# A change to a kernel

A Trainium2 kernel in Tile. Each change is traced through the code before it is run; then its result is given, and at the end why.

## The inputs

From the reference program:

~~~python
D_MODEL = 1024
BATCH = 1
SEQ = 1024
DEPTH = 1
CONV_WIDTH = D_MODEL
CONV_SIZE = 31
SSM_WIDTH = D_MODEL // 2
SSM_GROUP = 16
SSM_GROUPS = SSM_WIDTH // SSM_GROUP
SSM_STATE = 64
DT_MIN = 0.001
DT_MAX = 0.1
RMS_EPS = 1e-6
LN_EPS = 1e-5
IN_SPLITS = (2 * CONV_WIDTH, CONV_WIDTH, SSM_WIDTH, SSM_WIDTH, D_MODEL, D_MODEL)
IN_WIDTH = sum(IN_SPLITS)
IN_OFFSETS = [int(v) for v in np.cumsum(IN_SPLITS)[:-1]]
kernel_name = "hybrid_conformer_conv_s5_gated_block"
_drawn_inputs = setup_inputs
def setup_inputs(seed: int = 0) -> dict:
    key = jax.random.key(seed)
    ks = jax.random.split(key, 24)
    f32 = jnp.float32
    nrm = lambda k, shape, scale: jax.random.normal(k, shape, f32) * scale
    L, G, P, H = DEPTH, SSM_GROUPS, SSM_STATE, SSM_GROUP
    n = jnp.arange(P, dtype=f32)
    log_dt = (jnp.log(DT_MIN) + jax.random.uniform(ks[11], (L, G), f32)
              * (jnp.log(DT_MAX) - jnp.log(DT_MIN)))
    return {
        "x": jax.random.normal(ks[0], (BATCH, SEQ, D_MODEL), f32),
        "pre_norm_gain": 1.0 + nrm(ks[1], (L, D_MODEL), 0.05),
        "w_in": nrm(ks[2], (L, D_MODEL, IN_WIDTH), D_MODEL ** -0.5),
        "conv_w": nrm(ks[3], (L, CONV_SIZE, CONV_WIDTH), CONV_SIZE ** -0.5),
        "conv_b": nrm(ks[4], (L, CONV_WIDTH), 0.02),
        "conv_ln_gain": 1.0 + nrm(ks[5], (L, CONV_WIDTH), 0.05),
        "conv_ln_bias": nrm(ks[6], (L, CONV_WIDTH), 0.02),
        "w_conv_out": nrm(ks[7], (L, CONV_WIDTH, D_MODEL), CONV_WIDTH ** -0.5),
        "ssm_lambda_re": -0.5 + nrm(ks[8], (L, G, P), 0.01),
        "ssm_lambda_im": jnp.pi * n + nrm(ks[9], (L, G, P), 0.01),
        "ssm_log_dt": log_dt,
        "ssm_b_re": nrm(ks[12], (L, G, P, H), (2.0 * H) ** -0.5),
        "ssm_b_im": nrm(ks[13], (L, G, P, H), (2.0 * H) ** -0.5),
        "ssm_c_re": nrm(ks[14], (L, G, H, P), (2.0 * P) ** -0.5),
        "ssm_c_im": nrm(ks[15], (L, G, H, P), (2.0 * P) ** -0.5),
        "ssm_d": nrm(ks[16], (L, G, H), 1.0),
        "w_ssm_glu": nrm(ks[17], (L, SSM_WIDTH, SSM_WIDTH), SSM_WIDTH ** -0.5),
        "b_ssm_glu": nrm(ks[18], (L, SSM_WIDTH), 0.02),
        "w_ssm_out": nrm(ks[19], (L, SSM_WIDTH, D_MODEL), SSM_WIDTH ** -0.5),
        "w_out": nrm(ks[20], (L, D_MODEL, D_MODEL), D_MODEL ** -0.5),
        "post_norm_gain": 1.0 + nrm(ks[21], (L, D_MODEL), 0.05),
    }
def setup_inputs(seed=0):
    import zlib
    import numpy as np
    out = dict(_drawn_inputs(seed))
    spreads = {}
    factors = {'conv_ln_bias': 4.297,
     'ssm_lambda_re': 8.0,
     'ssm_b_re': 3.612,
     'ssm_b_im': 3.635,
     'ssm_c_re': 3.617,
     'ssm_c_im': 3.573,
     'b_ssm_glu': 8.0}
    for name, (base, spread) in spreads.items():
        noise = np.random.default_rng([zlib.crc32(name.encode()), seed]).standard_normal(out[name].shape)
        drawn = base * np.exp(spread * noise) if base else spread * noise
        out[name] = __import__('jax').numpy.asarray(drawn.astype(out[name].dtype))
    for name, factor in factors.items():
        out[name] = (out[name] * factor).astype(out[name].dtype)
    return out
~~~

## The kernel

This version passes the check below.

~~~python
import math
from contextlib import ExitStack
import concourse.bass as bass
import concourse.tile as tile
from concourse import mybir
from concourse._compat import with_exitstack
F32 = mybir.dt.float32
F32R = mybir.dt.float32r
AF = mybir.ActivationFunctionType
ALU = mybir.AluOpType
RMS_EPS = 1e-6
LN_EPS = 1e-5
MAGIC = 12582912.0
E_F32 = 2.7182817459106445
E_FIX = 1.0 - math.log(E_F32)
I2PI = 1.0 / (2.0 * math.pi)
TWO_PI = 6.283185
def _round12(v):
    m, e = math.frexp(v)
    return math.ldexp(round(m * 4096.0) / 4096.0, e)
C1 = _round12(I2PI)
C2 = _round12(I2PI - C1)
C3 = I2PI - C1 - C2
M_CA, M_CB, M_ZC, M_US, M_ZS, M_GC, M_GS = 0, 8, 16, 24, 28, 32, 40
@with_exitstack
def tile_hybrid_block(
    ctx: ExitStack,
    tc: tile.TileContext,
    x: bass.AP,
    xt: bass.AP,
    w_us: bass.AP,
    w_in: bass.AP,
    w_co: bass.AP,
    w_glu: bass.AP,
    w_so: bass.AP,
    w_out: bass.AP,
    pre_g: bass.AP,
    post_g: bass.AP,
    conv_w: bass.AP,
    chan: bass.AP,
    bglu: bass.AP,
    lam: bass.AP,
    bmat: bass.AP,
    cmat: bass.AP,
    dmat: bass.AP,
    ident_in: bass.AP,
    cst_in: bass.AP,
    iota_in: bass.AP,
    out: bass.AP,
):
    nc = tc.nc
    V, A, G, PE = nc.vector, nc.scalar, nc.gpsimd, nc.tensor
    const = ctx.enter_context(tc.tile_pool(name="const", bufs=1))
    small = ctx.enter_context(tc.tile_pool(name="small", bufs=3))
    xpool = ctx.enter_context(tc.tile_pool(name="xpool", bufs=2))
    tp = ctx.enter_context(tc.tile_pool(name="tp", bufs=NT))
    wp = ctx.enter_context(tc.tile_pool(name="wp", bufs=2))
    ep = ctx.enter_context(tc.tile_pool(name="ep", bufs=2))
    ps = ctx.enter_context(tc.tile_pool(name="ps", bufs=2, space=bass.MemoryType.PSUM))
    gb_scr = nc.dram_tensor("gb_scratch", (8, 128, 1024), F32, kind="Internal").ap()
    zc_scr = nc.dram_tensor("zc_scratch", (8, 128, 1024), F32, kind="Internal").ap()
    us_scr = nc.dram_tensor("us_scratch", (4, 128, 1024), F32, kind="Internal").ap()
    ys_scr = nc.dram_tensor("ys_scratch", (4, 128, 1024), F32, kind="Internal").ap()
    gc_scr = nc.dram_tensor("gc_scratch", (8, 128, 1024), F32, kind="Internal").ap()
    def T(name, dt=F32):
        return tp.tile([128, 1024], dt, tag="T", name=name)
    def PS(name, tag):
        return ps.tile([128, 1024], F32, tag=tag, name=name)
    def f32(t):
        return t.bitcast(F32)
    ident = const.tile([128, 128], F32, name="ident")
    cst = const.tile([128, 4], F32, name="cst")
    chn = const.tile([128, 3, 8], F32, name="chn")
    bgl = const.tile([128, 4], F32, name="bgl")
    cw = const.tile([128, 8, 32], F32, name="cw")
    hs = const.tile([128, 8, 16], F32, name="hs")
    nb1 = const.tile([128, 8], F32, name="nb1")
    b2 = const.tile([128, 8], F32, name="b2")
    mhalf = const.tile([128, 8], F32, name="mhalf")
    halfpi = const.tile([128, 1], F32, name="halfpi")
    iota = const.tile([128, 128], F32, name="iota")
    gcol = const.tile([128, 8], F32, name="gcol")
    lamt = const.tile([128, 3, 32], F32, name="lamt")
    sgn = cst[:, 0:1]
    nsgn = cst[:, 1:2]
    nsgn2pi = cst[:, 2:3]
    xv = x.rearrange("(n t) d -> t n d", t=8)
    ov = out.rearrange("(n t) d -> t n d", t=8)
    V.memset(mhalf, -0.5)
    V.memset(halfpi, math.pi / 2)
    scrap = small.tile([128, 1], F32, tag="scrap", name="scrap", bufs=1)
    A.activation(out=scrap, in_=halfpi, func=AF.Copy)
    xraw = {}
    def load_xt(k):
        xraw[k] = T(f"xt{k}")
        nc.sync.dma_start(out=xraw[k], in_=xt[k])
    wus, wusr = {}, {}
    def us_weights(k2, parts=1):
        wusr[k2] = wp.tile([128, 1024], F32, tag="wraw", name=f"wusr{k2}", bufs=WRAW)
        n = 768 // parts
        nc.sync.dma_start(out=wusr[k2][:, 0:n], in_=w_us[k2][:, 0:n])
    def us_weights_rest(k2):
        nc.sync.dma_start(out=wusr[k2][:, 384:768], in_=w_us[k2][:, 384:768])
    def us_split(k2, part, parts):
        if part == 0:
            wus[k2] = (wp.tile([128, 1024], F32R, tag="wh", name=f"wush{k2}", bufs=WHL),
                       wp.tile([128, 1024], F32R, tag="wl", name=f"wusl{k2}", bufs=WHL))
        h, l = wus[k2]
        n = 768 // parts
        s = slice(part * n, (part + 1) * n)
        A.activation(out=h[:, s], in_=wusr[k2][:, s], func=AF.Copy)
        V.tensor_tensor(out=l[:, s], in0=wusr[k2][:, s], in1=f32(h[:, s]), op=ALU.subtract)
        clk.fg(0.95 / parts)
    xh = xpool.tile([128, 8, 1024], F32R, tag="X", name="xh")
    xl = xpool.tile([128, 8, 1024], F32R, tag="X", name="xl")
    ssq8 = const.tile([128, 8], F32, name="ssq8")
    r8t = const.tile([128, 8], F32, name="r8t")
    def x_raw(k):
        A.activation(out=xh[:, k, :], in_=xraw[k], func=AF.Copy, scale=gcol[:, k:k + 1])
        V.scalar_tensor_tensor(out=xl[:, k, :], in0=xraw[k], scalar=gcol[:, k:k + 1], in1=f32(xh[:, k, :]),
                               op0=ALU.mult, op1=ALU.subtract)
        clk.fg(1.28)
    xin = {}
    def load_x(t):
        xin[t] = T(f"xin{t}")
        nc.sync.dma_start(out=xin[t], in_=xv[t])
    def x_square(t):
        xi = xin.pop(t)
        A.activation(out=xi, in_=xi, func=AF.Square, accum_out=ssq8[:, t:t + 1])
    def x_rms():
        G.tensor_scalar(out=ssq8, in0=ssq8, scalar1=1.0 / 1024, scalar2=RMS_EPS, op0=ALU.mult, op1=ALU.add)
        G.tensor_tensor(out=r8t, in0=ssq8, in1=mhalf, op=ALU.pow)
    def x_spread(rb):
        for t in range(8):
            PE.transpose(rb[:, t * 128:(t + 1) * 128], r8t[:, t:t + 1].to_broadcast([128, 128]), ident)
        rbc = T("rbc")
        A.activation(out=rbc, in_=rb, func=AF.Copy)
        return rbc
    def x_scale(k, rbc):
        V.scalar_tensor_tensor(out=xraw[k], in0=xraw[k], scalar=gcol[:, k:k + 1], in1=rbc, op0=ALU.mult, op1=ALU.mult)
        clk.fg(1.28)
    def x_norm(k):
        xn = xraw.pop(k)
        A.activation(out=xh[:, k, :], in_=xn, func=AF.Copy)
        V.tensor_tensor(out=xl[:, k, :], in0=xn, in1=f32(xh[:, k, :]), op=ALU.subtract)
        clk.fg(1.2)
    usU = {}
    usT = {}
    def us_copy(m, p):
        usT[m] = T(f"usT{m}")
        A.activation(out=usT[m], in_=p, func=AF.Copy)
    def us_out(m, rbc):
        u = usT.pop(m)
        V.tensor_tensor(out=u, in0=u, in1=rbc, op=ALU.mult)
        clk.fg(1.2)
        nc.sync.dma_start(out=us_scr[m], in_=u)
    def us_in(m):
        usU[m] = T(f"U{m}")
        src = us_scr[m].rearrange("(g h) (t n) -> t h g n", g=8, t=8)
        for t in range(8):
            nc.sync.dma_start(out=usU[m][16 * (7 - t):16 * (8 - t)].rearrange("p (g n) -> p g n", g=8), in_=src[t])
    def sp(name, shape=(128, 32)):
        return const.tile(list(shape), F32, name=name)
    def s5_params(P):
        cnt, scount = [0], [0]
        spar = T("spar")
        def st(name):
            scount[0] += 1
            return spar[:, scount[0] * 32 - 32:scount[0] * 32]
        def nt():
            cnt[0] += 1
            return small.tile([128, 32], F32, tag=f"sp{cnt[0] % 12}", name=f"spt{cnt[0]}", bufs=1)
        def tt(o, a, b, op):
            V.tensor_tensor(out=o, in0=a, in1=b, op=op)
            return o
        ebase2 = st("ebase")
        V.memset(ebase2, E_F32)
        def exp(o, a):
            r = nt()
            for i in range(4):
                g_ = slice(i * 8, i * 8 + 8)
                G.tensor_tensor(out=r[:, g_], in0=ebase2[:, g_], in1=a[:, g_], op=ALU.pow)
                yield 0.0, 1.6
            t = nt()
            V.scalar_tensor_tensor(out=t, in0=a, scalar=E_FIX, in1=r, op0=ALU.mult, op1=ALU.mult)
            tt(o, r, t, ALU.add)
        ldt, lr, li = lamt[:, 0, :], lamt[:, 1, :], lamt[:, 2, :]
        yield 0.1, 0
        dt, mag = st("dt"), st("mag")
        yield from exp(dt, ldt)
        lrdt = tt(nt(), lr, dt, ALU.mult)
        yield from exp(mag, lrdt)
        th = tt(st("theta"), li, dt, ALU.mult)
        thh_r = const.tile([128, 32], F32R, name="thh")
        V.tensor_copy(thh_r, th)
        thh = f32(thh_r)
        thl = tt(st("thl"), th, thh, ALU.subtract)
        f = st("turnf")
        s = st("turns")
        p1 = nt()
        V.tensor_scalar(out=p1, in0=thh, scalar1=C1, scalar2=None, op0=ALU.mult)
        def rnd(o, a):
            V.tensor_scalar(out=o, in0=a, scalar1=MAGIC, scalar2=MAGIC, op0=ALU.add, op1=ALU.subtract)
            return o
        k1 = rnd(nt(), p1)
        tt(f, p1, k1, ALU.subtract)
        q2 = nt()
        V.tensor_scalar(out=q2, in0=thl, scalar1=C1, scalar2=None, op0=ALU.mult)
        V.scalar_tensor_tensor(out=s, in0=thh, scalar=C2, in1=q2, op0=ALU.mult, op1=ALU.add)
        q3 = nt()
        V.tensor_scalar(out=q3, in0=thh, scalar1=C3, scalar2=None, op0=ALU.mult)
        q4 = nt()
        V.scalar_tensor_tensor(out=q4, in0=thl, scalar=C2, in1=q3, op0=ALU.mult, op1=ALU.add)
        tt(s, s, q4, ALU.add)
        yield 1.5, 0
        k2 = rnd(nt(), s)
        tt(s, s, k2, ALU.subtract)
        ph = tt(nt(), f, s, ALU.add)
        k3 = rnd(nt(), ph)
        tt(f, f, k3, ALU.subtract)
        ph = tt(st("phi"), f, s, ALU.add)
        phh_r = const.tile([128, 32], F32R, name="phh")
        V.tensor_copy(phh_r, ph)
        phh = f32(phh_r)
        phl = tt(nt(), f, phh, ALU.subtract)
        phl = tt(nt(), phl, s, ALU.add)
        t8 = nt()
        V.tensor_scalar(out=t8, in0=phh, scalar1=8.0, scalar2=None, op0=ALU.mult)
        k4 = rnd(nt(), t8)
        tauh = tt(sp("tauh"), t8, k4, ALU.subtract)
        taul = sp("taul")
        V.tensor_scalar(out=taul, in0=phl, scalar1=8.0, scalar2=None, op0=ALU.mult)
        sn = st("sn")
        A.activation(out=sn, in_=ph, func=AF.Sin, scale=TWO_PI)
        ab = st("abphi")
        A.activation(out=ab, in_=ph, func=AF.Abs)
        cs = st("cs")
        A.activation(out=cs, in_=ab, func=AF.Sin, scale=-TWO_PI, bias=halfpi)
        yield 1.6, 1.5
        PR = const.tile([128, 9, 32], F32, name="PR")
        PI = const.tile([128, 9, 32], F32, name="PI")
        sPI = const.tile([128, 9, 32], F32, name="sPI")
        nPR = const.tile([128, 9, 32], F32, name="nPR")
        V.memset(PR[:, 0, :], 1.0)
        V.memset(PI[:, 0, :], 0.0)
        ar = tt(PR[:, 1, :], mag, cs, ALU.mult)
        ai = tt(PI[:, 1, :], mag, sn, ALU.mult)
        ta = small.tile([128, 4, 32], F32, tag="pta", name="pta", bufs=1)
        tb = small.tile([128, 4, 32], F32, tag="ptb", name="ptb", bufs=1)
        def cmul(lo, n, by):
            br = PR[:, by:by + 1, :].to_broadcast([128, n, 32])
            bi = PI[:, by:by + 1, :].to_broadcast([128, n, 32])
            xr, xi = PR[:, lo:lo + n, :], PI[:, lo:lo + n, :]
            d = slice(lo + by, lo + by + n)
            a_, b_ = ta[:, 0:n, :], tb[:, 0:n, :]
            tt(a_, xr, br, ALU.mult)
            tt(b_, xi, bi, ALU.mult)
            tt(PR[:, d, :], a_, b_, ALU.subtract)
            tt(a_, xr, bi, ALU.mult)
            tt(b_, xi, br, ALU.mult)
            tt(PI[:, d, :], a_, b_, ALU.add)
        cmul(1, 1, 1)
        yield 1.0, 0
        cmul(1, 2, 2)
        yield 0.8, 0
        cmul(1, 4, 4)
        yield 1.2, 0
        V.tensor_scalar(out=sPI, in0=PI, scalar1=sgn, scalar2=None, op0=ALU.mult)
        V.tensor_scalar(out=nPR, in0=PR, scalar1=nsgn, scalar2=None, op0=ALU.mult)
        r8 = sp("r8")
        tt(r8, mag, mag, ALU.mult)
        tt(r8, r8, r8, ALU.mult)
        tt(r8, r8, r8, ALU.mult)
        yield 1.0, 0
        am1 = nt()
        V.tensor_scalar(out=am1, in0=ar, scalar1=1.0, scalar2=None, op0=ALU.subtract)
        d1 = tt(nt(), lr, lr, ALU.mult)
        d2 = tt(nt(), li, li, ALU.mult)
        den = tt(nt(), d1, d2, ALU.add)
        rden = nt()
        V.reciprocal(out=rden, in_=den)
        n1 = tt(nt(), am1, lr, ALU.mult)
        n2 = tt(nt(), ai, li, ALU.mult)
        zr = tt(nt(), n1, n2, ALU.add)
        zr = tt(st("zr"), zr, rden, ALU.mult)
        n1 = tt(nt(), ai, lr, ALU.mult)
        n2 = tt(nt(), am1, li, ALU.mult)
        zi = tt(nt(), n1, n2, ALU.subtract)
        zi = tt(nt(), zi, rden, ALU.mult)
        sz = st("sz")
        V.tensor_scalar(out=sz, in0=zi, scalar1=sgn, scalar2=None, op0=ALU.mult)
        yield 1.5, 0
        bb = T("bb").rearrange("p (r g h) -> p r g h", r=2, g=32)
        bbar, bsw = bb[:, 0], bb[:, 1]
        tmp = T("bbtmp")
        tmp = tmp[:, 0:512].rearrange("p (g h) -> p g h", g=32)
        zrb = zr.unsqueeze(2).to_broadcast([128, 32, 16])
        szb = sz.unsqueeze(2).to_broadcast([128, 32, 16])
        tt(bbar, bmt[:, 0], zrb, ALU.mult)
        tt(tmp, bmt[:, 1], szb, ALU.mult)
        tt(bbar, bbar, tmp, ALU.add)
        yield 1.8, 0
        tt(bsw, bmt[:, 1], zrb, ALU.mult)
        tt(tmp, bmt[:, 0], szb, ALU.mult)
        yield 1.8, 0
        tt(bsw, bsw, tmp, ALU.subtract)
        P.update(PR=PR, PI=PI, sPI=sPI, nPR=nPR, r8=r8, bbar=bbar, bsw=bsw, tauh=tauh, taul=taul)
    y32 = {}
    def s5_quarter(c, P):
        g0 = c * 8
        gs = slice(g0, g0 + 8)
        def v4(t):
            return t.rearrange("p (g j h) -> p g j h", g=8, j=8)
        def v3(t):
            return t.rearrange("p (g n) -> p g n", g=8)
        def pw(t, lo):
            return t[:, lo:lo + 8, gs].rearrange("p j g -> p g j").unsqueeze(3).to_broadcast([128, 8, 8, 16])
        def bc(t):
            return t[:, gs, :].unsqueeze(2).to_broadcast([128, 8, 8, 16])
        def mul(o, x0, x1):
            V.tensor_tensor(out=o, in0=x0, in1=x1, op=ALU.mult)
        def pe(f, cost):
            for g in range(8):
                f(g, slice(g * 128, (g + 1) * 128))
            clk.now += cost
        RT = T(f"RT{c}")
        tmp = T(f"tmp{c}")
        mul(v4(RT), pw(P["PR"], 0), bc(P["bbar"]))
        yield 1.15, 0
        mul(v4(tmp), pw(P["sPI"], 0), bc(P["bsw"]))
        yield 1.15, 0
        V.tensor_tensor(out=RT, in0=RT, in1=tmp, op=ALU.add)
        yield 1.15, 2.5
        rp = PS(f"rp{c}", "aux")
        pe(lambda g, s: PE.transpose(rp[:, s], RT[:, s], ident), 0.9)
        R = T(f"R{c}")
        A.activation(out=R, in_=rp, func=AF.Copy)
        U = usU[c]
        O1 = T(f"O1_{c}")
        mul(v4(O1), pw(P["nPR"], 1), bc(cmt[:, 0]))
        yield 1.15, 0
        tmp = T(f"otmp{c}")
        mul(v4(tmp), pw(P["PI"], 1), bc(cmt[:, 1]))
        yield 1.15, 3.4
        epp = PS(f"ep{c}", "aux")
        pe(lambda g, s: PE.matmul(epp[:, s], lhsT=R[:, s], rhs=U[:, s], start=True, stop=True), 1.8)
        V.tensor_tensor(out=O1, in0=O1, in1=tmp, op=ALU.subtract)
        O0 = small.tile([128, 8, 16], F32, tag="O0", name=f"O0_{c}", bufs=1)
        V.tensor_scalar(out=O0, in0=cmt[:, 0, gs, :], scalar1=nsgn, scalar2=None, op0=ALU.mult)
        Et = T(f"Et{c}")
        A.activation(out=Et, in_=epp, func=AF.Copy)
        E2 = T(f"E2{c}")
        nc.sync.dma_start(out=E2[0:64], in_=Et[64:128])
        nc.sync.dma_start(out=E2[64:128], in_=Et[0:64])
        yield 1.3, 0
        nb = iota.unsqueeze(1).to_broadcast([128, 8, 128])
        thb = P["tauh"][:, gs].unsqueeze(2).to_broadcast([128, 8, 128])
        tlb = P["taul"][:, gs].unsqueeze(2).to_broadcast([128, 8, 128])
        ta = T(f"ta{c}")
        mul(v3(ta), nb, thb)
        yield 1.15, 2.5
        kp = PS(f"kp{c}", "aux")
        def kmm(g, s):
            lw = P["bbar"][:, g0 + g, :]
            PE.matmul(kp[0:16, g * 128:g * 128 + 16], lhsT=lw, rhs=O0[:, g, :], start=True, stop=True)
            PE.matmul(kp[0:16, g * 128 + 16:(g + 1) * 128], lhsT=lw, rhs=O1[:, g * 128:g * 128 + 112],
                      start=True, stop=True)
        pe(kmm, 1.8)
        tb = T(f"tb{c}")
        mul(v3(tb), nb, tlb)
        yield 1.15, 0
        tk = T(f"tk{c}")
        V.tensor_tensor(out=tk, in0=ta, in1=tb, op=ALU.add)
        yield 1.15, 0
        kr = T(f"kr{c}")
        krv, kpv = v3(kr[0:16]), v3(kp[0:16])
        A.activation(out=krv[:, :, 16:128], in_=kpv[:, :, 16:128], func=AF.Copy)
        V.tensor_tensor(out=krv[:, :, 0:16], in0=kpv[:, :, 0:16], in1=dmt[:, gs, :], op=ALU.add)
        Mt = T(f"Mt{c}")
        G.memset(Mt, 0.0)
        V.tensor_scalar(out=tk, in0=tk, scalar1=MAGIC, scalar2=MAGIC, op0=ALU.add, op1=ALU.subtract)
        yield 0.9, 0
        for j in range(8):
            lo = 16 * (7 - j)
            nc.sync.dma_start(out=v3(Mt)[16 * j:16 * j + 16, :, lo:128], in_=krv[:, :, 0:128 - lo])
        V.tensor_tensor(out=ta, in0=ta, in1=tk, op=ALU.subtract)
        yield 1.15, 0
        V.tensor_tensor(out=ta, in0=ta, in1=tb, op=ALU.add)
        Sn, Cs = tk, tb
        A.activation(out=Sn, in_=ta, func=AF.Sin, scale=nsgn2pi)
        A.activation(out=ta, in_=ta, func=AF.Abs)
        A.activation(out=Cs, in_=ta, func=AF.Sin, scale=-TWO_PI, bias=halfpi)
        yield 1.15, 3.2
        mul(E2, E2, Sn)
        yield 1.15, 1.5
        mul(Et, Et, Cs)
        yield 1.15, 0
        V.tensor_tensor(out=Et, in0=Et, in1=E2, op=ALU.add)
        yield 1.15, 0
        Zs = T(f"Zs{c}")
        for g in range(8):
            s = slice(g * 128, (g + 1) * 128)
            V.tensor_tensor_scan(out=Zs[:, s], data0=P["r8"][:, g0 + g:g0 + g + 1].to_broadcast([128, 128]),
                                 data1=Et[:, s], initial=0.0, op0=ALU.mult, op1=ALU.add)
        Zw = T(f"Zw{c}")
        nc.sync.dma_start(out=Zw[0:64], in_=Zs[64:128])
        nc.sync.dma_start(out=Zw[64:128], in_=Zs[0:64])
        if c < 3:
            us_in(c + 1)
        yield 1.6, 0
        mul(Et, Zs, Cs)
        yield 1.15, 3.0
        mul(Zw, Zw, Sn)
        yield 1.15, 0
        Sx = T(f"Sx{c}")
        V.memset(v3(Sx)[:, :, 0:1], 0.0)
        V.tensor_tensor(out=v3(Sx)[:, :, 1:128], in0=v3(Et)[:, :, 0:127], in1=v3(Zw)[:, :, 0:127],
                        op=ALU.subtract)
        yield 1.2, 5.3
        yp = PS(f"yp{c}", "aux")
        def ymm(g, s):
            PE.matmul(yp[:, s], lhsT=Mt[:, s], rhs=U[:, s], start=True, stop=False)
            PE.matmul(yp[:, s], lhsT=O1[:, s], rhs=Sx[:, s], start=False, stop=True)
        pe(ymm, 3.5)
        yt = T(f"yt{c}")
        A.activation(out=yt, in_=yp, func=AF.Gelu_apprx_tanh)
        nc.sync.dma_start(out=ys_scr[c], in_=yt)
        yield 0.0, 5.0
        y32[c] = T(f"y32_{c}")
        src = ys_scr[c].rearrange("(j h) (g n) -> g h j n", j=8, g=8)
        for g in range(8):
            nc.sync.dma_start(out=y32[c][16 * g:16 * g + 16].rearrange("p (j n) -> p j n", j=8), in_=src[g])
        yield 0.0, 0.1
    acc = {}
    conv_q = []
    def conv_gate(c, sg, pa):
        ext = ep.tile([128, 3, 7, 132], F32, tag="ext", name=f"ext{c}")
        V.memset(ext[:, 0:2, 3:7, 0:4], 0.0)
        V.tensor_tensor(out=ext[:, 0:2, 3:7, 4:132],
                        in0=pa.rearrange("p (i e n) -> p e i n", i=4, e=2),
                        in1=sg.rearrange("p (i e n) -> p e i n", i=4, e=2), op=ALU.mult)
        V.tensor_tensor(out=ext[:, 2, 3:7, :], in0=ext[:, 0, 3:7, :], in1=ext[:, 1, 3:7, :], op=ALU.add)
        A.activation(out=ext[:, :, 0:3, 1:132], in_=ext[:, :, 4:7, 0:131], func=AF.Copy)
        clk.fg(1.9)
        return ext
    def conv_taps(c, ext):
        acc[c] = T(f"acc{c}")
        av = acc[c].rearrange("p (i e n) -> p e i n", i=4, e=2)
        ye, yo = av[:, 0], av[:, 1]
        pp = T(f"pp{c}").rearrange("p (e i n) -> p e i n", e=2, i=4)
        p0, p1 = pp[:, 0], pp[:, 1]
        def src(e, r):
            a_, b_ = divmod(r, 4)
            return ext[:, e, 3 - b_:7 - b_, 4 - a_:132 - a_]
        A.activation(out=p0, in_=src(0, 0), func=AF.Copy, scale=cw[:, c, 0:1])
        A.activation(out=p1, in_=src(1, 0), func=AF.Identity, scale=cw[:, c, 1:2], bias=nb1[:, c:c + 1])
        A.activation(out=yo, in_=src(2, 0), func=AF.Copy, scale=hs[:, c, 0:1])
        yield 0.0, 2.2
        for r in range(1, 16):
            for e, o, w in ((0, p0, cw[:, c, 2 * r:2 * r + 1]), (1, p1, cw[:, c, 2 * r + 1:2 * r + 2]),
                            (2, yo, hs[:, c, r:r + 1])):
                if e == 1 and r == 15:
                    continue
                V.scalar_tensor_tensor(out=o, in0=src(e, r), scalar=w, in1=o, op0=ALU.mult, op1=ALU.add)
                yield 0.665, 0
        V.scalar_tensor_tensor(out=ye[:, 1:4, :], in0=p0[:, 1:4, :], scalar=b2[:, c:c + 1], in1=p1[:, 0:3, :],
                               op0=ALU.add, op1=ALU.add)
        V.scalar_tensor_tensor(out=yo, in0=p0, scalar=-1.0, in1=yo, op0=ALU.mult, op1=ALU.add)
        yield 1.2, 0
        V.scalar_tensor_tensor(out=ye[:, 0, 1:128], in0=p0[:, 0, 1:128], scalar=b2[:, c:c + 1],
                               in1=p1[:, 3, 0:127], op0=ALU.add, op1=ALU.add)
        V.tensor_scalar(out=ye[:, 0, 0:1], in0=p0[:, 0, 0:1], scalar1=chn[:, 0, c:c + 1], scalar2=None,
                        op0=ALU.add)
        V.tensor_tensor(out=yo, in0=yo, in1=p1, op=ALU.subtract)
        yield 1.1, 0
    conv_left = [8]
    def conv_chain():
        while conv_left[0]:
            if not conv_q:
                yield 0.0, 0.5
                continue
            c, e = conv_q[0]
            for v in conv_taps(c, e):
                yield v
            conv_q.pop(0)
            conv_left[0] -= 1
            clk.add(f"st{c}", ln_stat(c))
            yield 0.0, 0.0
    st8 = const.tile([128, 8, 8, 6], F32, name="st8")
    mv8 = const.tile([128, 8, 2], F32, name="mv8")
    lnr8 = const.tile([128, 2, 8], F32, name="lnr8")
    stat_left, ln_done = [8], [False]
    def ln_stat(c):
        yield 0.0, 5.0
        p = PS(f"lnp{c}", "aux")
        for t in range(8):
            PE.transpose(p[:, t * 128:(t + 1) * 128], acc[c][:, t * 128:(t + 1) * 128], ident)
        clk.now += 0.9
        yield 0.0, 2.0
        for t in range(8):
            V.bn_stats(out=st8[:, t, c, :], in_=p[:, t * 128:(t + 1) * 128])
            if t % 4 == 3:
                yield 0.9, 0.0
        stat_left[0] -= 1
        yield 0.0, 0.0
    zcr = {}
    def zload(c):
        zcr[c] = T(f"zcr{c}")
        nc.sync.dma_start(out=zcr[c], in_=zc_scr[c])
    def ln_chain():
        while stat_left[0]:
            yield 0.0, 0.5
        for t in range(8):
            V.bn_aggr(out=mv8[:, t, :], in_=st8[:, t])
        yield 1.6, 0.0
        V.tensor_scalar(out=lnr8[:, 1, :], in0=mv8[:, :, 1], scalar1=LN_EPS, scalar2=None, op0=ALU.add)
        G.tensor_tensor(out=lnr8[:, 0, :], in0=lnr8[:, 1, :], in1=mhalf, op=ALU.pow)
        yield 0.2, 2.0
        V.scalar_tensor_tensor(out=lnr8[:, 1, :], in0=mv8[:, :, 0], scalar=-1.0, in1=lnr8[:, 0, :],
                               op0=ALU.mult, op1=ALU.mult)
        yield 0.2, 0.5
        spread = [PS(f"ln{n}", "aux") for n in "rm"]
        for i, p in enumerate(spread):
            for t in range(8):
                PE.transpose(p[:, t * 128:(t + 1) * 128], lnr8[:, i, t:t + 1].to_broadcast([128, 128]), ident)
        clk.now += 1.8
        zload(0)
        zload(1)
        yield 0.0, 3.0
        def gate(c):
            V.tensor_tensor(out=acc[c], in0=acc[c], in1=zcr[c], op=ALU.mult)
            if c + 2 < 8:
                zload(c + 2)
        for c in range(8):
            V.tensor_tensor(out=acc[c], in0=spread[0], in1=acc[c], op=ALU.mult)
            V.tensor_tensor(out=acc[c], in0=spread[1], in1=acc[c], op=ALU.add)
            A.activation(out=acc[c], in_=acc[c], func=AF.Silu, scale=chn[:, 1, c:c + 1], bias=chn[:, 2, c:c + 1])
            yield 2.3, 0.0
            if c:
                gate(c - 1)
                yield 1.15, 0.0
        gate(7)
        yield 1.15, 0.0
        ln_done[0] = True
        yield 0.0, 0.0
    class Clock:
        def __init__(self):
            self.now = 0.0
            self.dve = 0.0
            self.tasks = []
        def fg(self, cost):
            self.dve = max(self.dve, self.now) + cost
        def run(self, i):
            t = self.tasks[i]
            try:
                cost, delay = next(t[0])
            except StopIteration:
                self.tasks.pop(i)
                return
            start = max(self.dve if cost else 0.0, t[1])
            if cost:
                self.dve = start + cost
            t[1] = start + cost + delay
        def tick(self, dt):
            self.now += dt
            while True:
                for i, t in enumerate(self.tasks):
                    if max(t[1], self.dve) <= self.now:
                        self.run(i)
                        break
                else:
                    return
        def add(self, name, gen):
            self.tasks.append([gen, self.now, name])
        def until(self, name, cond):
            while not cond():
                self.run([t[2] for t in self.tasks].index(name))
    clk = Clock()
    yh, yl, y2h, y2l = {}, {}, {}, {}
    raws, wt = {}, {}
    order = []
    def wsrc(kind, m):
        base = {"cb": M_CB, "ca": M_CA, "gc": M_GC, "gs": M_GS, "zc": M_ZC, "zs": M_ZS, "us": M_US}
        if kind in base:
            return w_in[base[kind] + m], 8
        return {"glu": (w_glu, 4), "so": (w_so, 4), "co": (w_co, 8), "wo": (w_out, 8)}[kind][0][m], \
            {"glu": 4, "so": 4, "co": 8, "wo": 8}[kind]
    rnext, wnext = [0], [0]
    def wload():
        if rnext[0] < len(order):
            u = order[rnext[0]]
            rnext[0] += 1
            src, kt = wsrc(*u)
            raw = wp.tile([128, 1024], F32, tag="wraw", name=f"wr_{u[0]}{u[1]}", bufs=WRAW)
            nc.sync.dma_start(out=raw[:, 0:kt * 128], in_=src)
            raws[u] = (raw, kt)
    def wsplit_h():
        if wnext[0] < len(order):
            u = order[wnext[0]]
            wnext[0] += 1
            raw, kt = raws.pop(u)
            n = kt * 128
            h = wp.tile([128, 1024], F32R, tag="wh", name=f"wh_{u[0]}{u[1]}", bufs=WHL)
            A.activation(out=h[:, 0:n], in_=raw[:, 0:n], func=AF.Copy)
            half[0] = (u, raw, h, n)
    def wsplit_l():
        if half[0]:
            u, raw, h, n = half[0]
            half[0] = None
            l = wp.tile([128, 1024], F32R, tag="wl", name=f"wl_{u[0]}{u[1]}", bufs=WHL)
            V.tensor_tensor(out=l[:, 0:n], in0=raw[:, 0:n], in1=f32(h[:, 0:n]), op=ALU.subtract)
            clk.fg(1.14 * n / 1024)
            wt[u] = (h, l)
            wload()
    half, posts = [None], []
    def post(f):
        posts.append(f)
    def flush():
        while posts:
            posts.pop(0)()
    def js(j):
        return slice(j * 512, (j + 1) * 512)
    def product(name, u, rh, rl, tag="mm"):
        p = PS(name, tag)
        h, l = wt.pop(u)
        kt = wsrc(*u)[1]
        for k in range(kt):
            ks = slice(k * 128, (k + 1) * 128)
            for lhs, rhs, st, sp_ in ((h, rh, k == 0, False), (h, rl, False, False), (l, rh, False, k == kt - 1)):
                for j in range(2):
                    PE.matmul(p[:, js(j)], lhsT=lhs[:, ks], rhs=rhs(k, j), start=st, stop=sp_)
            if kt == 4 and k == 0:
                wsplit_h()
            if k == (1 if kt == 8 else 0):
                flush()
            if kt == 8 and k == 2:
                wsplit_h()
            if k == (4 if kt == 8 else 1):
                wsplit_l()
            clk.tick(1.296)
        return p
    def proj(u, tag="mm"):
        return product(f"p{u[0]}{u[1]}", u, lambda k, j: xh[:, k, js(j)], lambda k, j: xl[:, k, js(j)], tag)
    pairs = [[("cb", c), ("ca", c)] for c in range(8)]
    fill = [("gc", m) for m in range(8)] + [("zc", m) for m in range(8)]
    zs, glu = [("zs", m) for m in range(4)], [("glu", m) for m in range(4)]
    gso = [[("gs", m), ("so", m)] for m in range(8)]
    gc, zc = fill[0:8], fill[8:16]
    seq = pairs[0] + gc[0:1] + pairs[1] + gc[1:8] + pairs[2] + zc[0:2] + pairs[3] + zc[2:4]
    seq += [("yhl", 0)] + glu + zs[0:1] + pairs[4] + zs[1:4] + [("y2", 0)] + pairs[5] + gso[0] + gso[1] + pairs[6]
    seq += gso[2] + gso[3] + pairs[7] + zc[4:6] + gso[4] + zc[6:8] + gso[5] + gso[6][0:1] + gso[7][0:1] + [("cu", 0)]
    seq += gso[6][1:2] + gso[7][1:2]
    seq += [("co", m) for m in range(8)]
    NOW = ("yhl", "y2", "cu")
    order += [("us", 3)] + [u for u in seq if u[0] not in NOW] + [("wo", k) for k in range(WHL)]
    nc.sync.dma_start(out=gcol, in_=pre_g)
    xraw[0] = T("xt0")
    nc.sync.dma_start(out=xraw[0][:, 0:512], in_=xt[0][:, 0:512])
    us_weights(0, 2)
    nc.sync.dma_start(out=xraw[0][:, 512:1024], in_=xt[0][:, 512:1024])
    load_xt(1)
    us_weights_rest(0)
    load_xt(2)
    us_weights(1)
    load_xt(3)
    nc.sync.dma_start(out=lamt, in_=lam)
    nc.sync.dma_start(out=cst, in_=cst_in)
    nc.sync.dma_start(out=ident, in_=ident_in)
    load_xt(4)
    load_xt(5)
    P5 = {}
    P5_ready, s5_done = [False], [False]
    def s5_chain():
        yield from s5_params(P5)
        for c in range(4):
            while not P5_ready[0]:
                yield 0.0, 0.5
            yield from s5_quarter(c, P5)
        yield 0.0, 5.0
        for c in range(4):
            yh[c], yl[c] = T(f"yh{c}", F32R), T(f"yl{c}", F32R)
            A.activation(out=yh[c], in_=y32[c], func=AF.Copy)
            V.tensor_tensor(out=yl[c], in0=y32[c], in1=f32(yh[c]), op=ALU.subtract)
            yield 1.15, 0
        s5_done[0] = True
        yield 0.0, 0.0
    bmt = T("bmt").rearrange("p (r g h) -> p r g h", r=2, g=32)
    cmt = T("cmt").rearrange("p (r g h) -> p r g h", r=2, g=32)
    dmt = T("dmt")[0:16, 0:512].rearrange("p (g h) -> p g h", g=32)
    clk.now = clk.dve = 0.0
    usp = {m: PS(f"usp{m}", "aux" if m == 2 else "mm") for m in range(3)}
    warm = T("warm")
    V.memset(warm[:, 0:640], 0.0)
    pw_ = PS("warm", "aux")
    for _ in range(WARM):
        PE.matmul(pw_[:, 0:512], lhsT=warm[:, 512:640], rhs=warm[:, 0:512], start=True, stop=True)
    for j in range(2):
        s = js(j)
        A.activation(out=xh[:, 0, s], in_=xraw[0][:, s], func=AF.Copy, scale=gcol[:, 0:1])
        if j == 0:
            us_split(0, 0, 2)
        V.scalar_tensor_tensor(out=xl[:, 0, s], in0=xraw[0][:, s], scalar=gcol[:, 0:1], in1=f32(xh[:, 0, s]),
                               op0=ALU.mult, op1=ALU.subtract)
    clk.fg(1.4)
    x_raw(1)
    us_split(0, 1, 2)
    rbc = None
    for k in range(8):
        if k == 0:
            us_weights(2)
            load_xt(6)
            load_xt(7)
            for t in range(3):
                load_x(t)
            clk.add('s5', s5_chain())
        if k == 1:
            us_weights(3)
            for t in range(3, 8):
                load_x(t)
        if k == 2:
            for d_, s_ in ((chn, chan), (cw, conv_w), (iota, iota_in), (bgl, bglu), (bmt, bmat), (cmt, cmat),
                           (dmt, dmat)):
                nc.sync.dma_start(out=d_, in_=s_)
        if k == 5:
            x_square(6)
            x_square(7)
        if k + 2 < 8:
            x_raw(k + 2)
            if k % 2 == 0:
                us_split(k // 2 + 1, 0, 1)
        for t in {2: (0,), 3: (1, 2, 3), 4: (4, 5)}.get(k, ()):
            x_square(t)
        if k == 5:
            x_rms()
        if k == 6:
            V.tensor_scalar(out=nb1, in0=chn[:, 0, :], scalar1=-1.0, scalar2=None, op0=ALU.mult)
            V.tensor_scalar(out=b2, in0=chn[:, 0, :], scalar1=2.0, scalar2=None, op0=ALU.mult)
            cwv = cw.rearrange("p c (r e) -> p c r e", e=2)
            V.tensor_tensor(out=hs, in0=cwv[:, :, :, 0], in1=cwv[:, :, :, 1], op=ALU.add)
            clk.fg(0.6)
        if k == 5:
            for _ in range(WRAW):
                wload()
        h, l = wus[k // 2]
        c0 = (k % 2) * 384
        kk = [slice(c0 + m * 128, c0 + m * 128 + 128) for m in range(3)]
        passes = ((h, xh), (l, xh), (h, xl))
        for n_, (m, i) in enumerate([(m, i) for i in range(3) for m in range(3)]):
            lhs, rhs = passes[i]
            steps = [(m, i, 0), (m, i, 1)]
            if k == 0:
                steps = [((2 * n_ + e) % 3, (2 * n_ + e) // 3 % 3, (2 * n_ + e) // 9) for e in range(2)]
            for m_, i_, j in steps:
                lhs, rhs = passes[i_]
                js_ = slice(j * 512, (j + 1) * 512)
                PE.matmul(usp[m_][:, js_], lhsT=lhs[:, kk[m_]], rhs=rhs[:, k, js_], start=(k == 0 and i_ == 0),
                          stop=(k == 7 and i_ == 2))
            if k == 6 and n_ == 1:
                wsplit_h()
                wsplit_l()
            if k == 6 and n_ == 6:
                rbc = x_spread(PS("rb", "aux"))
                clk.dve = max(clk.dve, clk.now + 1.5)
                for k_ in range(4):
                    x_scale(k_, rbc)
            clk.tick(0.45)
    for m in range(3):
        us_copy(m, usp[m])
    h, l = wt.pop(("us", 3))
    usp[3] = PS("usp3", "aux")
    for k in range(8):
        ks = slice(k * 128, (k + 1) * 128)
        for lhs, rhs, st, sp_ in ((h, xh, k == 0, False), (h, xl, False, False), (l, xh, False, k == 7)):
            for j in range(2):
                PE.matmul(usp[3][:, js(j)], lhsT=lhs[:, ks], rhs=rhs[:, k, js(j)], start=st, stop=sp_)
        x_norm(k)
        if k == 1:
            wsplit_h()
        if k == 2:
            wsplit_l()
        if k < 4:
            x_scale(k + 4, rbc)
        clk.tick(1.296)
    us_copy(3, usp[3])
    us_out(0, rbc)
    us_in(0)
    def us_rest():
        for m in range(1, 4):
            us_out(m, rbc)
            yield 0.0, 8.0
    P5_ready[0] = True
    clk.add('us', us_rest())
    clk.add('conv', conv_chain())
    mgh, mgl = {}, {}
    hold, sgs, gbk = {}, {}, {}
    def split(dst_h, dst_l, src):
        A.activation(out=dst_h, in_=src, func=AF.Copy)
        V.tensor_tensor(out=dst_l, in0=src, in1=f32(dst_h), op=ALU.subtract)
        clk.fg(1.15)
    def mul_y(m, t):
        V.tensor_tensor(out=y32[m], in0=y32[m], in1=t, op=ALU.mult)
        clk.fg(1.15)
    def report(s_):
        if VERBOSE:
            print(f"{clk.now:8.1f} dve {clk.dve:8.1f} {s_} conv_left {conv_left[0]} pending {len(conv_q)} s5 {s5_done[0]} ln {ln_done[0]}")
    for u in seq:
        kind, m = u
        report(u)
        if kind == "cb":
            p = proj(u)
            def f(p=p, m=m):
                sg = T(f"sg{m}")
                A.activation(out=sg, in_=p, func=AF.Sigmoid)
                hold["sg"] = sg
        elif kind == "ca":
            p = proj(u)
            def f(p=p, m=m):
                if len(conv_q) == 2:
                    n = conv_left[0]
                    clk.until('conv', lambda: conv_left[0] < n)
                conv_q.append((m, conv_gate(m, hold.pop("sg"), p)))
        elif kind in ("gc", "zc"):
            p = proj(u)
            def f(p=p, m=m, kind=kind):
                t = T(f"{kind}t{m}")
                A.activation(out=t, in_=p, func=AF.Sigmoid if kind == "gc" else AF.Silu)
                nc.sync.dma_start(out=(gc_scr if kind == "gc" else zc_scr)[m], in_=t)
        elif kind == "yhl":
            clk.until('s5', lambda: s5_done[0])
            continue
        elif kind == "glu":
            p = product(f"pgl{m}", u, lambda k, j: yh[k][:, js(j)], lambda k, j: yl[k][:, js(j)])
            def f(p=p, m=m):
                t = T(f"glt{m}")
                A.activation(out=t, in_=p, func=AF.Sigmoid, bias=bgl[:, m:m + 1])
                post(lambda: mul_y(m, t))
        elif kind == "zs":
            p = proj(u)
            def f(p=p, m=m):
                t = T(f"zst{m}")
                A.activation(out=t, in_=p, func=AF.Silu)
                V.tensor_tensor(out=y32[m], in0=y32[m], in1=t, op=ALU.mult)
                clk.fg(1.15)
                y2h[m], y2l[m] = T(f"y2h{m}", F32R), T(f"y2l{m}", F32R)
                split(y2h[m], y2l[m], y32[m])
        elif kind == "y2":
            clk.add('ln', ln_chain())
            continue
        elif kind == "gs":
            p = proj(u)
            def f(p=p, m=m):
                sgs[m] = T(f"gst{m}")
                A.activation(out=sgs[m], in_=p, func=AF.Sigmoid)
        elif kind == "so":
            p = product(f"pso{m}", u, lambda k, j: y2h[k][:, js(j)], lambda k, j: y2l[k][:, js(j)])
            def f(p=p, m=m):
                t = sgs.pop(m)
                V.tensor_tensor(out=t, in0=p, in1=t, op=ALU.mult)
                clk.fg(1.15)
                nc.sync.dma_start(out=gb_scr[m], in_=t)
        elif kind == "cu":
            flush()
            clk.until('conv', lambda: not conv_left[0])
            for c in range(8):
                if any(t_[2] == f"st{c}" for t_ in clk.tasks):
                    clk.until(f"st{c}", lambda c=c: not any(t_[2] == f"st{c}" for t_ in clk.tasks))
            clk.until('ln', lambda: ln_done[0])
            cuh = xpool.tile([128, 8, 1024], F32R, tag="X", name="cuh")
            cul = xpool.tile([128, 8, 1024], F32R, tag="X", name="cul")
            cu_left = [8]
            def cu_chain():
                for c in range(8):
                    A.activation(out=cuh[:, c, :], in_=acc[c], func=AF.Copy)
                    V.tensor_tensor(out=cul[:, c, :], in0=acc[c], in1=f32(cuh[:, c, :]), op=ALU.subtract)
                    cu_left[0] -= 1
                    yield 1.15, 0.0
            clk.add('cu', cu_chain())
            continue
        elif kind == "co":
            clk.until('cu', lambda: not cu_left[0])
            sgt = T(f"sgr{m}")
            nc.sync.dma_start(out=sgt, in_=gc_scr[m])
            gbt = T(f"gbr{m}")
            nc.sync.dma_start(out=gbt, in_=gb_scr[m])
            p = product(f"pco{m}", u, lambda k, j: cuh[:, k, js(j)], lambda k, j: cul[:, k, js(j)])
            def f(p=p, m=m, sgt=sgt, gbt=gbt):
                V.tensor_tensor(out=sgt, in0=p, in1=sgt, op=ALU.mult)
                V.tensor_tensor(out=sgt, in0=sgt, in1=gbt, op=ALU.add)
                mgh[m], mgl[m] = T(f"mgh{m}", F32R), T(f"mgl{m}", F32R)
                split(mgh[m], mgl[m], sgt)
        post(f)
    wsplit_h()
    wsplit_l()
    flush()
    woh, wol = {}, {}
    xw = [xpool.tile([128, 8, 1024], F32R, tag="X", name=f"wox{i}") for i in range(2)]
    for k in range(8):
        if k < WHL:
            if ("wo", k) not in wt:
                wsplit_h()
                wsplit_l()
            woh[k], wol[k] = wt[("wo", k)]
        else:
            raw = wp.tile([128, 1024], F32, tag="wraw", name=f"wor{k}", bufs=WRAW)
            nc.sync.dma_start(out=raw, in_=w_out[k])
            woh[k], wol[k] = xw[0][:, k, :], xw[1][:, k, :]
            split(woh[k], wol[k], raw)
    pog = T("postg")
    nc.sync.dma_start(out=pog, in_=post_g.partition_broadcast(128))
    def out_k(p, t, k, jj=(0, 1)):
        s = slice(t * 128, (t + 1) * 128)
        for lhs, rhs, st, sp_ in ((mgh, woh, k == 0, False), (mgh, wol, False, False), (mgl, woh, False, k == 7)):
            for j in jj:
                PE.matmul(p[:, js(j)], lhsT=lhs[k][:, s], rhs=rhs[k][:, js(j)], start=st, stop=sp_)
    def out_load(t):
        xo[t] = T(f"xo{t}")
        nc.sync.dma_start(out=xo[t], in_=xv[t])
    xo = {}
    def out_last(pj, t):
        o, q = T(f"o{t}"), T(f"q{t}")
        ssq = small.tile([128, 3], F32, tag="ossq3", name=f"ossq{t}")
        v = small.tile([128, 1], F32, tag="ov", name=f"ov{t}")
        xt = xo.pop(t)
        V.tensor_tensor(out=o[:, js(0)], in0=pj[0], in1=pog[:, js(0)], op=ALU.mult)
        A.activation(out=q[:, js(0)], in_=pj[0], func=AF.Square, accum_out=ssq[:, 0:1])
        V.tensor_scalar(out=v, in0=ssq[:, 0:1], scalar1=1.0 / 1024, scalar2=RMS_EPS, op0=ALU.mult, op1=ALU.add)
        A.activation(out=q[:, js(1)], in_=pj[1], func=AF.Square, accum_out=ssq[:, 1:2])
        V.scalar_tensor_tensor(out=v, in0=ssq[:, 1:2], scalar=1.0 / 1024, in1=v, op0=ALU.mult, op1=ALU.add)
        V.tensor_tensor(out=o[:, js(1)], in0=pj[1], in1=pog[:, js(1)], op=ALU.mult)
        r = small.tile([128, 1], F32, tag="rstd", name=f"orstd{t}")
        G.tensor_tensor(out=r, in0=v, in1=mhalf[:, 0:1], op=ALU.pow)
        for i in range(2):
            V.scalar_tensor_tensor(out=o[:, js(i)], in0=o[:, js(i)], scalar=r, in1=xt[:, js(i)], op0=ALU.mult,
                                   op1=ALU.add)
            nc.sync.dma_start(out=ov[t][:, js(i)], in_=o[:, js(i)])
    def out_tail(pj, t):
        o = T(f"o{t}")
        q = T(f"q{t}")
        n = 1024 // len(pj)
        ssq = small.tile([128, 2], F32, tag="ossq", name=f"ossq{t}")
        for i, p in enumerate(pj):
            s = slice(i * n, (i + 1) * n)
            A.activation(out=q[:, s], in_=p, func=AF.Square, accum_out=ssq[:, i:i + 1])
            V.tensor_tensor(out=o[:, s], in0=p, in1=pog[:, s], op=ALU.mult)
        v = small.tile([128, 1], F32, tag="ov", name=f"ov{t}")
        if len(pj) > 1:
            V.tensor_tensor(out=v, in0=ssq[:, 0:1], in1=ssq[:, 1:2], op=ALU.add)
        V.tensor_scalar(out=v, in0=v if len(pj) > 1 else ssq[:, 0:1], scalar1=1.0 / 1024, scalar2=RMS_EPS,
                        op0=ALU.mult, op1=ALU.add)
        r = small.tile([128, 1], F32, tag="rstd", name=f"orstd{t}")
        G.tensor_tensor(out=r, in0=v, in1=mhalf[:, 0:1], op=ALU.pow)
        xt = xo.pop(t)
        for i in range(len(pj)):
            s = slice(i * n, (i + 1) * n)
            V.scalar_tensor_tensor(out=o[:, s], in0=o[:, s], scalar=r, in1=xt[:, s], op0=ALU.mult, op1=ALU.add)
            nc.sync.dma_start(out=ov[t][:, s], in_=o[:, s])
    pt = [PS(f"po{t}", "aux" if t < 2 else "mm") for t in range(4)]
    for k in range(8):
        for t in range(4):
            out_k(pt[t], t, k)
    out_load(0)
    out_load(1)
    for t in range(4):
        if t < 3:
            out_load(t + 2)
        out_tail([pt[t]], t)
    for t in range(4, 7):
        p = PS(f"po{t}", "aux" if t < 6 else "mm")
        for k in range(8):
            out_k(p, t, k)
        out_load(t + 1)
        out_tail([p], t)
    pl = [PS(f"po7{j}", "mm" if j else "aux") for j in range(2)]
    for j in range(2):
        for k in range(8):
            out_k(pl[j], 7, k, (j,))
    out_last([pl[j][:, js(j)] for j in range(2)], 7)
VERBOSE = False
NT = 21
WRAW = 2
WHL = 2
WARM = 2
_INS = ["x", "xt", "w_us", "w_in", "w_co", "w_glu", "w_so", "w_out", "pre_g", "post_g", "conv_w", "chan",
        "bglu", "lam", "bmat", "cmat", "dmat", "ident", "cst", "iota"]
def _layout(inp):
    import numpy as np
    f = np.float32
    d = {}
    d["x"] = inp["x"][0]
    d["xt"] = inp["x"][0].reshape(128, 8, 1024).transpose(2, 1, 0).reshape(8, 128, 1024)
    w = inp["w_in"][0]
    d["w_us"] = w[:, 3072:3456].reshape(4, 2, 128, 384).transpose(0, 2, 1, 3).reshape(4, 128, 768)
    def stat(a):
        k, m = a.shape
        return a.reshape(k // 128, 128, m // 128, 128).transpose(2, 1, 0, 3).reshape(m // 128, 128, k)
    wi = stat(w)
    d["w_in"] = wi
    d["w_co"] = stat(inp["w_conv_out"][0])
    d["w_glu"] = stat(inp["w_ssm_glu"][0])
    d["w_so"] = stat(inp["w_ssm_out"][0])
    d["w_out"] = inp["w_out"][0].reshape(8, 128, 1024)
    d["pre_g"] = inp["pre_norm_gain"][0].reshape(8, 128).T
    d["post_g"] = inp["post_norm_gain"][0]
    cw = np.concatenate([inp["conv_w"][0][::-1], np.zeros((1, 1024), f)], 0)
    d["conv_w"] = cw.reshape(32, 8, 128).transpose(2, 1, 0)
    col = lambda a: a.reshape(-1, 128).T
    d["chan"] = np.stack([col(inp["conv_b"][0]), col(inp["conv_ln_gain"][0]), col(inp["conv_ln_bias"][0])], 1)
    d["bglu"] = col(inp["b_ssm_glu"][0])
    lr, li = inp["ssm_lambda_re"][0].T, inp["ssm_lambda_im"][0].T
    ldt = np.broadcast_to(inp["ssm_log_dt"][0][None, :], (64, 32))
    d["lam"] = np.stack([np.concatenate([a, a], 0) for a in (ldt, lr, li)], 1)
    br, bi = inp["ssm_b_re"][0].transpose(1, 0, 2), inp["ssm_b_im"][0].transpose(1, 0, 2)
    d["bmat"] = np.stack([np.concatenate([br, bi], 0), np.concatenate([bi, br], 0)], 1)
    cr, ci = inp["ssm_c_re"][0].transpose(2, 0, 1), inp["ssm_c_im"][0].transpose(2, 0, 1)
    d["cmat"] = np.stack([np.concatenate([cr, ci], 0), np.concatenate([ci, cr], 0)], 1)
    dm = np.zeros((16, 32, 16), f)
    for h in range(16):
        dm[h, :, h] = inp["ssm_d"][0][:, h]
    d["dmat"] = dm
    d["ident"] = np.eye(128, dtype=f)
    cst = np.zeros((128, 4), f)
    cst[:64, 0], cst[64:, 0] = -1.0, 1.0
    cst[:64, 1], cst[64:, 1] = 1.0, -1.0
    cst[:64, 2], cst[64:, 2] = TWO_PI, -TWO_PI
    d["cst"] = cst
    d["iota"] = np.tile(np.arange(128, dtype=f)[None, :], (128, 1))
    return d
def kernel(**inputs):
    import numpy as np
    import concourse.bacc as _bacc
    from concourse.bass_utils import run_bass_kernel_spmd as _run
    nc = _bacc.Bacc("TRN2", target_bir_lowering=False, num_devices=1)
    data = _layout({k: np.asarray(v) for k, v in inputs.items()})
    arrays, args = {}, []
    for name in _INS:
        a = np.ascontiguousarray(data[name])
        arrays[f"in_{name}_dram"] = a
        args.append(nc.dram_tensor(f"in_{name}_dram", a.shape, mybir.dt.from_np(a.dtype), kind="ExternalInput").ap())
    o = nc.dram_tensor("out_0_dram", (1024, 1024), F32, kind="ExternalOutput").ap()
    with tile.TileContext(nc) as tc, tc.manual_schedule():
        tile_hybrid_block(tc, *args, o)
    r = _run(nc, [arrays], core_ids=[0])
    return r.results[0]["out_0_dram"].reshape(1, 1024, 1024)
~~~

## The check

Each version is built for the chip and then run in the instruction-level simulator with its race detector on. The run must end, and the outputs must be finite and agree with the reference within bounds. A version can fail by a data race, a semaphore race, a deadlock, NaN or inf, wrong values, a read of memory that it has not written, or a refusal by the build. The simulator fills memory that was never written with NaN and refuses most reads of bytes that still belong to an earlier tile. Tile gives a tile its slot at its first write; tiles of one tag take their slots in the order in which the code first writes them, while other ready work may be reordered; a deadlock over slots is found when the kernel is built. The race detector takes semaphore waits and drains, with what follows from them, as order. Queue order serves between TensorE's matmuls and transposes, except in the row-tile case below; on another engine it does not order a compute instruction's write after an earlier compute instruction's read, whatever the distance. It also counts as data races, when nothing orders them, two engines on one PSUM bank and 32-partition quadrant, reads included; two matmuls from different row tiles of one tiling mode into one bank and quadrant; and two Pool instructions in which different Q7 cores both read or both write the same 16 partitions, the cores being counted from each operand's start partition. A wait on an engine's compute instruction covers its earlier compute instructions. Most reads of SBUF or PSUM bytes last written under another tensor's name are refused, padding included.

## Change 1, to the kernel above

~~~diff
--- before.py
+++ after.py
@@ -637,6 +637,9 @@
                 wsplit_h()
             if k == (4 if kt == 8 else 1):
                 wsplit_l()
+            if k == 6 and u == ("gc", 0):
+                wsplit_h()
+                wsplit_l()
             clk.tick(1.296)
         return p
     def proj(u, tag="mm"):
@@ -976,9 +979,9 @@
             out_k(pl[j], 7, k, (j,))
     out_last([pl[j][:, js(j)] for j in range(2)], 7)
 VERBOSE = False
-NT = 21
+NT = 19
 WRAW = 2
-WHL = 2
+WHL = 3
 WARM = 2
 _INS = ["x", "xt", "w_us", "w_in", "w_co", "w_glu", "w_so", "w_out", "pre_g", "post_g", "conv_w", "chan",
         "bglu", "lam", "bmat", "cmat", "dmat", "ident", "cst", "iota"]
~~~

### Trace

1. Hunks.
- Hunk 1: in `product`, at `k == 6` of `("gc", 0)`, one extra `wsplit_h()`/`wsplit_l()`. It touches tags `wh`, `wl`, `wraw` and the counters `wnext`, `rnext`.
- Hunk 2: `NT` 21→19 (tag `T`). `WHL` 2→3 (bufs of `wh`, `wl`, the `wo` entries of `order`, the `k < WHL` branch).

2. Space. `T`, `wh` and `wl` tiles are each 128×1024×4 B, 4096 B per partition. `T` loses 8192 B, `wh` and `wl` gain 4096 B each. The net change is 0 B.

3. Split counter. `order` = us3 (0), cb0 (1), ca0 (2), gc0 (3), cb1 (4), …; 64 `seq` units, then wo0–wo2, length 68.
- Prologue: k=5 loads 0 and 1; k=6 splits 0 and loads 2; the `usp3` loop splits 1 and loads 3.
- The product on index i splits i+1. The gc0 product (3) splits 4 at k=2/4 and loads 6, then splits 5 at k=6 and loads 7.
- Was `raws[order[5]]` present? The ca0 product split 3 and loaded 5, so `raws.pop` finds it.
- From then on product i splits i+2. The last, co7 (64), splits 66 = wo1. The `wsplit_h(); wsplit_l()` after the loop splits 67 = wo2, so all three are in `wt` for `k < WHL`.

4. Slots of `wh`/`wl`. At gc0 k=6 the live tiles are 3 (in use), 4 and the new 5: three of three. The slot for 5 is the one from index 2, whose readers are the ca0 matmuls, all issued earlier. In a middle trip i, tile i+2 takes the slot of i−1, whose product is fully issued. At the end wo0 takes co5's slot, wo1 co6's, and wo2 co7's, whose matmuls precede it. No first write waits on later code.

5. `wraw`, 2 bufs. Load 7 takes the slot of raw 5, whose last reader is the `V.tensor_tensor` in `wsplit_l` just before `wload()`. For `wor3`, both raws 66 and 67 are consumed beforehand. `half[0]` was cleared at k=4, so the extra pair does not overwrite a pending half. The added ScalarE Copy and VectorE subtract use SBUF operands starting at partition 0, with tile dependencies tracked by Tile. `xw[i][:, 2, :]` is now neither written nor read, since `woh[2]` comes from `wt`.

6. Tag `T` with 19 slots: which tiles are live in the prologue? First writes in code order:
- xt0–xt5 (6), `warm` (7), which is freed after the two warm matmuls (6).
- k=0: xt6, xt7 (8), xin0–2 (11). The s5 task then writes `spar` through `V.memset(ebase2, …)` at an early tick (12). It needs `dve <= now`, and `spar` stays live until `bb` is formed.
- k=1: xin3–7 (17).
- k=2: `bmt`, `cmt`, `dmt` (20).
The xt tiles are held until `x_norm`, after the loop, so none frees.

7. Does 20 against 19 close a cycle? Timing of `spar`: `dve` is 1.4+0.475+1.28+0.475 = 3.63, then +1.28+0.95 = 5.86 at k=0, while `now` reaches 4.05. At k=1 `dve` is 7.14 and `now` reaches 8.1, so `spar` is written late in k=1. That is still before k=2, and the count stands. `dmt` is the 20th tile and must wait for a release. `x_square(0)` comes later in k=2 on ScalarE and frees xin0. It needs only the xin0 DMA and the ScalarE work before it: `x_raw(4)` and `us_split(2)`, whose loads were issued before `dmt`. The `dmt` DMA therefore stalls the sync queue briefly and then proceeds. By k=5 all xin tiles are freed, leaving 12, plus `bb`, `bbtmp` and `rbc` = 15.

8. After `usp`: `us_copy` adds usT0–2 while xt0–7 are live: 8 + bmt/cmt/dmt 3 + rbc + `spar` (and `bb`) + 3 = 16–18, which fits. `bmt` frees after the params.

9. S5 quarter 3 peak. Held: cmt, dmt, bb, y32_0–2 (6). Quarter tiles U, O1, Et, E2, ta, tb, tk, kr, Mt give 15; `dmt` and `kr` free soon. Conv adds acc0 (and acc1), pp and `sg`, giving 18–19, plus a transient gct. `acc` tiles stay until `cu`. Conv needs about 31 µs of VectorE time per channel and yields priority to s5, so one or two acc tiles are live. Transients free through earlier instructions, so the total is tight but can drain.

10. Later peaks.
- yhl: y32 4, yh/yl 8, acc0–3, pp = 17, plus `glt` = 18. yh/yl free after glu3, before y2h0 is posted.
- zs: y32 and y2 up to 9–10, acc0–4, pp, sg, zst ≈ 18.
- ln: y2 8 + acc 8 + zcr 2 = 18, with `gst6` and `gst7` held until so6/so7, which come after `cu`. That gives 20. At `cu`, `flush()` writes gst7 before `until('ln')`. Live then are y2 8, acc 8, gst6 and gst7 = 18. zcr0 is 19, and zcr1 waits on `gate(0)`, which needs only zcr0. `zload(1)` stalls the sync queue until then. `gate(0)` needs the spread and Silu, none of which are behind that DMA. zcr2 then waits on `gate(1)`, so the chain serialises on one slot. If the ln chain had run to its end earlier, the zcr slots are free before gst7 needs one.
- co: `sgr0`/`gbr0` follow the full `cu` chain, so the acc tiles are released. At co7: mg 12 + sgr6/gbr6 + sgr7/gbr7 = 16, mg6 18; then mg 14 + 2 + mg7 2 = 18.
- Tail: mg 16 + pog + xo0 + xo1 = 19. `out_load(2)` precedes `out_tail(0)`, and xo2 needs a slot.

11. Tail check. The mg tiles are read by `out_k` up to t=7, and `pog` likewise. xo0 frees only at the last `scalar_tensor_tensor` of `out_tail(0)`, which writes `o0`. `o0` and `q0` need slots, and they are first written after xo2. All 19 slots are held by tiles whose release needs `o0`, or needs po4–po7, whose PSUM slots wait on `out_tail(0)` reading `pt[0]`. With 21 slots, xo2 and one more tile fitted, and `q0` (20→21) freed itself for `o0`. With 19 the cycle is closed.

12. Weighing. The weight changes close. The tail slot cycle on `T` holds on every schedule and should be found at build as a deadlock.

Verdict before the run: it deadlocks (chance of passing: 3 in 100).

### Result

The version deadlocked.

~~~text
DeadlockException: Deadlock detected!
Tile xo2_5553 (needed by I-5554, InstDMACopy from kernel.py::920) is waiting for a slot of tag 'T' of pool 'tp' (bufs=19); all of that tag's slots are held by mgh0_4885, mgh1_4950, mgh2_5015, mgh3_5080, mgh4_5145, mgh5_5210, mgh6_5275, mgh7_5325, mgl0_4886, mgl1_4951, mgl2_5016, mgl3_5081, mgl4_5146, mgl5_5211, mgl6_5276, mgl7_5326, postg_5351, xo0_5549, xo1_5551.
Tile po4_5603 (needed by I-5604, InstMatmult from kernel.py::917) is waiting for a slot of tag 'aux' of pool 'ps' (bufs=2); all of that tag's slots are held by po0_5353, po1_5354.
If the tiles on a line above must be live at the same time, raise bufs= for their tag or give some of them another tag.
  line 1043, in kernel: with tile.TileContext(nc) as tc, tc.manual_schedule():
~~~

## Trying a fix

Step 11 found it: `xo2_5553` lacks a `T` slot among `bufs=19` (`mgh`, `mgl`, `postg`, `xo0`, `xo1`); `po4_5603` waits behind `po0` and `po1`. `out_tail(0)` needs two `T` slots. Moving `xo` to `wraw`, idle after `wor7`, supplies them without more space.

~~~diff
--- before.py
+++ after.py
@@ -917,5 +917,5 @@
                 PE.matmul(p[:, js(j)], lhsT=lhs[k][:, s], rhs=rhs[k][:, js(j)], start=st, stop=sp_)
     def out_load(t):
-        xo[t] = T(f"xo{t}")
+        xo[t] = wp.tile([128, 1024], F32, tag="wraw", name=f"xo{t}", bufs=WRAW)
         nc.sync.dma_start(out=xo[t], in_=xv[t])
     xo = {}
~~~

`T` then holds 17 lasting tiles, so `q0` and `o0` fit in 19. In `wraw`, `xo2` waits only for the last `scalar_tensor_tensor` of `out_tail(0)`, which needs no later DMA; later loads follow the same pattern. Space is unchanged. The message names no earlier wait, so the remaining risk is mainly a race or wrong value that the build stop hid. Chance of passing: 90 in 100.

The patched version passed the check.

The patch cures the fault for the check and keeps the whole change; the patched version was not run on a chip. The pass does not prove each hunk alone. "`out_tail(0)` needs two `T` slots" is false: `q0` frees its slot for `o0`, so one in turn suffices. Given up is loading `xo2` before `out_tail(0)` reads `xo0`. Placing each `out_load(t)` just before its `out_tail`, with `xo` left in `T`, should break the cycle too; that version was not run.

## Why change 1 failed

The rule comes from Tile's slot order: a tile takes its slot at its first write, tiles of one tag are first written in code order, and a slot returns only after the last access. The same tail lines stand in the passing kernel, where `NT = 21` protects them: the prefetched load is the 20th tile, `q0` the 21st, and `q0`, which nothing reads, frees its slot after the Square for `o0`.

On a chip. The build stops while the instructions are being ordered, so no program exists and nothing reaches a chip.

The trace in hindsight. The tail count of steps 10 and 11 decided it. Step 6 is false in one place: it lists the first write of `spar` under k=0, as the 12th tile. The clock holds that write back to late in k=1, after xin3–7, so it is the 17th; step 7 corrects the timing, and the total of 20 is unchanged. Steps 9 and 10 rested on estimates of live `acc` tiles from the clock; the patched version passed with `NT = 19`, so the earlier peaks of steps 7, 9 and 10 do drain.

To carry over. When the bufs of a shared pool tag are lowered, count the live tiles of that tag at every phase through to the tail, in first-write order, including prefetch loads issued before the code that would free a slot.
